# A change to a kernel

A Trainium2 kernel in raw Bass. Each change is traced through the code before it is run; then its result is given, and at the end why.

## The inputs

From the reference program:

~~~python
D_MODEL = 1024
BATCH = 1
SEQ = 1024
DEPTH = 2
GRID_W = 64
CTX_LEN = 256
N_MIXERS = 2
MIXER_MLA = 0
MIXER_CONV = 1
N_A = (DEPTH + 1) // 2
N_B = DEPTH // 2
MLA_HEADS = 8
Q_LORA = 384
KV_LORA = 128
NOPE_DIM = 128
ROPE_DIM = 64
V_DIM = 128
QK_DIM = NOPE_DIM + ROPE_DIM
ROPE_THETA = 10000.0
Q_BLOCK = 128
CONV_WIDTH = 31
FFN_DIM = 2816
FFN_CONV_WIDTH = 3
EPS = 1e-6
kernel_name = "hybrid_mla_conformer_dit_block"
_drawn_inputs = setup_inputs
def setup_inputs(seed: int = 0) -> dict:
    key = jax.random.key(seed)
    ks = iter(jax.random.split(key, 40))
    f32 = jnp.float32
    D = D_MODEL
    def nrm(shape, scale):
        return jax.random.normal(next(ks), shape, f32) * scale
    def gain(shape):
        return 1.0 + nrm(shape, 0.05)
    return {
        "x": nrm((BATCH, SEQ, D), 1.0),
        "c": nrm((BATCH, D), 1.0),
        "ctx": nrm((BATCH, CTX_LEN, D), 1.0),
        "c_ctx": nrm((D,), 1.0),
        "w_mod": nrm((DEPTH, D, 6 * D), 0.5 * D ** -0.5),
        "b_mod": nrm((DEPTH, 6 * D), 0.01),
        "g_pre_mix": gain((DEPTH, D)),
        "g_post_mix": gain((DEPTH, D)),
        "g_pre_ffn": gain((DEPTH, D)),
        "g_post_ffn": gain((DEPTH, D)),
        "mla_w_dqkv": nrm((N_A, D, Q_LORA + KV_LORA + ROPE_DIM), D ** -0.5),
        "mla_g_q": gain((N_A, Q_LORA)),
        "mla_w_uq": nrm((N_A, Q_LORA, MLA_HEADS * QK_DIM), Q_LORA ** -0.5),
        "mla_g_kv": gain((N_A, KV_LORA)),
        "mla_w_ukv": nrm((N_A, KV_LORA, MLA_HEADS * (NOPE_DIM + V_DIM)), KV_LORA ** -0.5),
        "mla_w_o": nrm((N_A, MLA_HEADS * V_DIM, D), (MLA_HEADS * V_DIM) ** -0.5),
        "cv_w_pw1": nrm((N_B, D, 2 * D), D ** -0.5),
        "cv_b_pw1": nrm((N_B, 2 * D), 0.01),
        "cv_w_dw": nrm((N_B, CONV_WIDTH, D), CONV_WIDTH ** -0.5),
        "cv_b_dw": nrm((N_B, D), 0.01),
        "cv_g_ln": gain((N_B, D)),
        "cv_b_ln": nrm((N_B, D), 0.01),
        "cv_w_pw2": nrm((N_B, D, D), D ** -0.5),
        "cv_b_pw2": nrm((N_B, D), 0.01),
        "ffn_w_up": nrm((DEPTH, D, 2 * FFN_DIM), D ** -0.5),
        "ffn_w_dw": nrm((DEPTH, FFN_CONV_WIDTH, 2 * FFN_DIM), FFN_CONV_WIDTH ** -0.5),
        "ffn_b_dw": nrm((DEPTH, 2 * FFN_DIM), 0.01),
        "ffn_w_down": nrm((DEPTH, FFN_DIM, D), FFN_DIM ** -0.5),
    }
def setup_inputs(seed=0):
    import zlib
    import numpy as np
    out = dict(_drawn_inputs(seed))
    spreads = {}
    factors = {'g_pre_mix': 3.317,
     'g_post_mix': 2.821,
     'g_post_ffn': 2.79,
     'mla_g_q': 8.0,
     'mla_g_kv': 3.296,
     'cv_b_pw1': 30.586,
     'cv_b_dw': 22.934,
     'cv_g_ln': 3.549,
     'cv_b_ln': 38.613,
     'cv_b_pw2': 28.891,
     'ffn_b_dw': 8.0}
    for name, (base, spread) in spreads.items():
        noise = np.random.default_rng([zlib.crc32(name.encode()), seed]).standard_normal(out[name].shape)
        drawn = base * np.exp(spread * noise) if base else spread * noise
        out[name] = jnp.asarray(drawn.astype(out[name].dtype))
    for name, factor in factors.items():
        out[name] = (out[name] * factor).astype(out[name].dtype)
    return out
~~~

## The kernel

This version passes the check below. Parts that the changes do not touch are left out, as marked.

~~~python
import math
from contextlib import ExitStack
import concourse.bass as bass
from concourse import mybir
P = 128
D = 1024
L = 1024
CTX = 256
KEYS = L + CTX
CB = D // P
HALF = 512
HEADS = 8
ROPE = 64
GRID_W = 64
NKB = KEYS // P
# ... lines 16 to 22 left out
U_DQKV, U_HEAD, U_WO = 0, 5, 13
# ... lines 24 to 42 left out
HALF_TAPS = TAPS // 2 + 1
PE_TAPS, PE_TAPS_LAST = 10, HALF_TAPS - 1
F_A, F_T, F_RT, F_ACCX, F_RAW, F_SQ, F_ACC, F_MD, F_END = 0, 8192, 10240, 11520, 11776, 13824, 15872, 16896, 19968
F_LATSQ = 5632
# ... lines 47 to 53 stand in the diff
X_RES, X_RES_LATE = (15872, 44544), 0
SIG, CONV_SUM, TAP_DIAGS, CONV_U, CONV_ACC = 8192, 10240, 15872, 28160, 31360
NEXT_H = (44544, 19968)
S_1, S_6, S_5, S_7, U_G, U_V, MAIN_T, SUMS = 0, 512, 1024, 1536, 2048, 3072, 4096, 6144
FIRST_T, FIRST_SUMS = 8192, (10240, 10752, 11264, SPARE)
PRODUCTS = (("gate", 0, "a"), ("s2", 1, "b"), ("s1", 2, "c"), ("s3", 3, "b"), ("gate", 4, "a"), ("s4", 5, "c"), ("val", 6, "b"))
BANKS = ({"a": 5, "c": 6, "b": 7}, {"a": 1, "c": 2, "b": 3})
def slot_of(u):
    return u if u < U_HEAD else (u - U_HEAD) % 2 if u < U_WO else (u - U_WO) % 4
# ... lines 63 to 87 left out
    at, count = {}, [0] * 4
# ... lines 89 to 93 left out
    for kind, n, slot in order:
        count[slot] += 1
        at[kind, n] = slot, 16 * count[slot]
    return at
LAND = landings()
def dn_landing(layer, d):
    s, before = d % 8, layer * (17 if d % 8 < 4 else 16)
# ... lines 101 to 124 left out
    for n, (b, half, c, k) in enumerate(order):
# ... lines 126 to 140 left out
    for n, (kind, what) in list(freed.items()):
        if kind == "add_next":
            freed[n] = freed[index[(*what, 1)]]
    before = {key: max([n + 1 for n, s in enumerate(stats[:stats.index(key)]) if s[2] == key[2]], default=0) for key in stats}
    return index, freed, sums, before
SQ_INDEX, SQ_FREED, SQ_SUMS, STAT_BEFORE = squares()
# ... lines 147 to 149 left out
        self.engine, self.sem, self.n, self.term = engine, sem, 0, 0
# ... lines 151 to 163 left out
def build(nc, xT, ctxT, units, modw, vecs, ident_d, fold_d, cs_d, outT):
    F32, F32R = mybir.dt.float32, mybir.dt.float32r
    ALU, ACT, AX = mybir.AluOpType, mybir.ActivationFunctionType, mybir.AxisListType
    MUL, ADD, SUB = ALU.mult, ALU.add, ALU.subtract
    xs_d = nc.dram_tensor("residual", (CB, P, L), F32, kind="Internal").ap()
    os_d = nc.dram_tensor("heads_out", (HEADS, P, L), F32, kind="Internal").ap()
    g_d = nc.dram_tensor("gated", (FB, P, L), F32, kind="Internal").ap()
    with ExitStack() as ctx:
        F, R = {}, {}
        for name, at, end in REGIONS:
            if at:
                with nc.sbuf_tensor(f"{name}_f32r", [P, end - at], F32R) as R[at]:
# ... lines 176 to 178 left out
        S = ctx.enter_context(nc.sbuf_tensor("small", [P, NC_SMALL], F32))
        ones = ctx.enter_context(nc.sbuf_tensor("ones", [P, P], F32))
        ident = ctx.enter_context(nc.sbuf_tensor("ident", [P, P], F32))
        PS = ctx.enter_context(nc.psum_tensor("psum", [P, 8 * HALF], F32))
        def sem(name):
            return ctx.enter_context(nc.semaphore(name))
        small_in, ctx_in, table_in = sem("small_in"), sem("ctx_in"), sem("table_in")
        x_in = [sem(f"x_in{s}") for s in range(CB // 2)]
        raw_in = [sem(f"raw_in{s}") for s in range(4)]
        dn_in = [sem(f"dn_in{s}") for s in range(8)]
        w_hi, w_lo = sem("w_hi"), sem("w_lo")
        mm_done, mm_free = sem("mm_done"), sem("mm_free")
        const_set = sem("const_set")
        sq_ready, sq_used = sem("sq_ready"), sem("sq_used")
        dq_in = [sem(f"dq_in{u}") for u in range(U_HEAD)]
        sums_out, std_ready, diag_ready, rt_out = sem("sums_out"), sem("std_ready"), sem("diag_ready"), sem("rt_out")
        rows_done, row_out, cols_out = sem("rows_done"), sem("row_out"), sem("cols_out")
        ctx_sq, ctx_added, kv_sq, shift_out, h_used, kr_turned, kr_folded = (
            sem("ctx_sq"), sem("ctx_added"), sem("kv_sq"), sem("shift_out"), sem("h_used"), sem("kr_turned"), sem("kr_folded"))
        silu_c = sem("silu_c")
        scale_in = [sem(f"scale_in{j}") for j in range(CB // 2)]
        shift_in = [sem(f"shift_in{k}") for k in range(CB)]
        mod_in = [sem(f"mod_in{s}") for s in range(2)]
        mod_acc, mod_mm, mod_out = sem("mod_acc"), sem("mod_mm"), sem("mod_out")
        ht_ready, h_act, h_hi, h_lo = sem("ht_ready"), sem("h_act"), sem("h_hi"), sem("h_lo")
        latent_in, mmx_done, lat_scaled, lat_hi, lat_lo = (
            sem("latent_in"), sem("mmx_done"), sem("lat_scaled"), sem("lat_hi"), sem("lat_lo"))
        pj_done, pj_free, pj_t, pj_hi, fold_done = sem("pj_done"), sem("pj_free"), sem("pj_t"), sem("pj_hi"), sem("fold_done")
        s_done, s_max, s_free, p_ready = sem("s_done"), sem("s_max"), sem("s_free"), sem("p_ready")
        tp_done, tp_hi, tp_lo, pt_free, o_free = sem("tp_done"), sem("tp_hi"), sem("tp_lo"), sem("pt_free"), sem("o_free")
        o_stored = [sem(f"o_stored{s}") for s in range(2)]
        blk_in = [sem(f"blk_in{k}") for k in range(CB)]
        y_out, sq_new, sq_added, sq_one = sem("y_out"), sem("sq_new"), sem("sq_added"), sem("sq_one")
        stat_sums, stat_std, stat_diag, stat_rt = sem("stat_sums"), sem("stat_std"), sem("stat_diag"), sem("stat_rt")
        y_scaled, x_new, x_pool, x_out, t_new, t_hi, t_lo, t_act, centred, mean_out, sq_pair = (
            sem("y_scaled"), sem("x_new"), sem("x_pool"), sem("x_out"), sem("t_new"), sem("t_hi"), sem("t_lo"), sem("t_act"), sem("centred"), sem("mean_out"), sem("sq_pair"))
        b_new, b_pool, b_hi, b_lo = sem("b_new"), sem("b_pool"), sem("b_hi"), sem("b_lo")
        s_new, s1_out, u_new, c22_new, c_new = sem("s_new"), sem("s1_out"), sem("u_new"), sem("c22_new"), sem("c_new")
        tap_mid, tap_g, tap_v, silu_g, g_new, g_out, g_hi, g_lo = (
# ... lines 218 to 223 stand in the diff
            return next(start for _, start, end in REGIONS if start <= at and at + n <= end)
        def f(at, n=L):
            start = region(at, n)
            return F[start][:, at - start:at - start + n]
        def r(at, n=L):
            start = region(at, n)
            return R[start][:, at - start:at - start + n]
        def A(k):
            return f(F_A + k * L)
        def h(k, part, half=None):
            at = R_H + part * CB * L + k * L
            return r(at) if half is None else r(at + half * HALF, HALF)
# ... lines 236 to 239 left out
        def hx(k, part):
            return r(R_G + part * CB * CTX + k * CTX, CTX)
        def raw(s):
            return f(F_RAW + s * L)
        def dq_raw(u):
            return f(F_RAW + u * L if u < 2 else F_MD + (u - 2) * L)
        def w(slot, part, at=0, n=L):
            base = R_W + slot * 2 * L if not isinstance(slot, int) or slot < 4 else R_KRW
            return r(base + part * L + at, n)
        def sq(n):
            return f(F_ACC) if n in (0, CB) else f((F_SQ if n < CB else F_LATSQ) + (n + 1) % 2 * L)
        def two(b):
            return PS[:, b * HALF:(b + 2) * HALF]
        def pair(m):
            return PS[:, (m % 2) * 2 * HALF:(m % 2 + 1) * 2 * HALF]
        def bank(b, n=HALF, at=0):
            return PS[:, b * HALF + at:b * HALF + at + n]
        RT_POST, RT_PRE, STAT = bank(1), bank(7), 3
        RT, RTX, RTKV = PS[:, 4 * HALF:6 * HALF], bank(6, CTX), PS[:, 2 * HALF:2 * HALF + KEYS]
        CQ, CKV, KRT = [f(F_A + k * L) for k in range(3)], f(3072, KEYS), f(4352, KEYS)
# ... lines 260 to 268 left out
        ODD_SUM = bank(2)
        def scale_w(k, n=1):
            return f(R_H + k * L, n * L)
# ... lines 272 to 278 stand in the diff
            return V[:, V_WDW + t * CB + i:V_WDW + t * CB + i + 1]
        def tap_sum(j, i):
            return S[:, C_WS + j * CB + i:C_WS + j * CB + i + 1] if j < HALF_TAPS - 1 else tap(TAPS - 1, i)
# ... lines 282 to 291 left out
        def half_unit(slot):
            return [[r(R_W + slot * L + part * HALF + k * P, P) for part in range(2)] for k in range(CB // 2)]
# ... lines 294 to 318 left out
            return A_half(k, 0) if b % 2 and half else f(X_RES[b % 2] + k * HALF, HALF)
        FOLD = f(F_ACCX, P)
        CS, ROPET, OST = f(F_SQ), [f(F_SQ + L + i * HALF, HALF) for i in range(2)], [f(F_ACC + i * HALF, HALF) for i in range(2)]
# ... lines 322 to 328 stand in the diff
            if not isinstance(value, int) or value > 0:
# ... lines 330 to 342 stand in the diff
        def head_of(par, i):
            c = (par + 1) // 2
            return (2 * i + c, c)
        def half_steps(step):
            step(0, 0, 0, turned=False, weighed=False)
            step(1, 1, 0, weighed=False)
# ... lines 349 to 351 left out
            step(16, 4, 3, scored=False)
            step(17, 5, 3, scored=False, turned=False)
        block = ctx.enter_context(nc.Block())
        @block.sync
        def _(sp):
            sp.dma_start(V[:, :], vecs).then_inc(small_in, 16)
            for j in range(CB // 2):
                sp.dma_start(scale_w(2 * j, 2).rearrange("p (k n) -> p k n", k=2),
                             modw[1, 2 * j:2 * j + 2].rearrange("k p n -> p k n")).then_inc(scale_in[j], 16)
            for u in range(2):
                sp.dma_start(dq_raw(u), units[u]).then_inc(dq_in[u], 16)
# ... lines 363 to 365 left out
            for k in range(CB):
                sp.dma_start(shift_w(k), modw[0, k]).then_inc(shift_in[k], 16)
            sp.dma_start(f(F_T, CB * CTX).rearrange("p (k n) -> p k n", k=CB), ctxT.rearrange("k p n -> p k n")).then_inc(ctx_in, 16)
            for u in range(2, U_HEAD):
                sp.dma_start(dq_raw(u), units[u]).then_inc(dq_in[u], 16)
            def load_unit(kind, n, u):
                slot = LAND[kind, n][0]
                sp.dma_start(raw(slot), units[u]).then_inc(raw_in[slot], 16)
            def load_units(first, last):
                for u in range(first, last):
                    wait(sp, w_lo, u - 1)
                    load_unit("unit", u, u)
            def load_up(layer, v):
                if v >= 4:
                    j, val = divmod(v - 4, 2)
                    sp.wait_ge(w_lo, W_FFN[layer] + (v - 3 if j < 3 else 6 + 7 * (j - 3) + 6 + val))
                load_unit(f"up{layer}", v, U_FFN[layer] + v)
            def load_residual(b, half):
                for k in range(CB):
                    src = xT if b == 0 else xs_d
                    sp.dma_start(x_res(b, half, k), src[k][:, half * HALF:(half + 1) * HALF]).then_inc(blk_in[k], 16)
            def store_x(b, half, k):
                if b == 3 and half and k % 2:
                    sp.wait_ge(x_pool, k // 2 + 1)
                else:
                    sp.wait_ge(x_new, 16 * b + CB * half + (k // 2 if b == 3 and half else k) + 1)
                dst = outT if b == 3 else xs_d
                sp.dma_start(dst[k][:, half * HALF:(half + 1) * HALF], A_half(k, half)).then_inc(x_out, 16)
            def store_g(layer, j):
                sp.wait_ge(g_new, FB * layer + j + 1)
                at = FIRST_T if j < 3 else MAIN_T
                sp.dma_start(g_d[j], f(at + L)).then_inc(g_out, 16)
            def load_down(layer, turn, j, gated):
# ... lines 399 to 401 left out
                else:
# ... lines 403 to 405 left out
                    if at % 2 or was % 2 == 0:
                        i = FB * at + (was if at % 2 else was // 2)
                        sp.wait_ge(w_lo, W_FFN[layer] + 139 + i + 1)
                    else:
                        sp.wait_ge(g_lo, 2 * FB * layer + FB * (at // 2) + was // 2 + 1)
                s, _, at = dn_landing(layer, d)
                if gated:
                    half = turn // 2
                    sp.wait_ge(g_out, 16 * (FB * layer + j + 1))
# ... lines 415 to 417 left out
                sp.dma_start(f(F_RAW + at, HALF), src).then_inc(dn_in[s], 16)
# ... lines 419 to 426 left out
            def ffn(layer, b):
# ... lines 428 to 440 left out
                for turn in range(4):
                    for j in range(FB):
# ... lines 443 to 449 left out
                        if turn == 1 and j == 4:
                            sp.wait_ge(mm_done, op_done(layer, MAIN - 1, 6))
                            sp.wait_ge(x_out, 16 * 16 * b)
# ... lines 453 to 457 left out
                        if turn == 3 and j == 15:
                            if b == 1:
                                sp.wait_ge(t_lo, T_BASE[1, 0] + CB)
# ... lines 461 to 470 stand in the diff
            sp.wait_ge(mod_mm, 11)
            sp.wait_ge(h_hi, 3 * CB)
            load_residual(0, 0)
            load_units(U_WO + 6, U_WO + 8)
            for v in range(2, 4):
                sp.wait_ge(w_lo, W_WO + 5 + v)
# ... lines 477 to 479 left out
            for q in range(4):
                sp.wait_ge(w_lo, W_FFN[0] + 139 + 3 * FB + 2 * q + 16)
# ... lines 482 to 484 left out
            for q in range(4, 2 * CB):
                sp.wait_ge(w_lo, W_PW1 + q - 3)
                load_unit("pw1", q, U_PW1 + q)
            for n in range(CB):
                sp.wait_ge(w_lo, W_PW1 + 2 * CB + n - 3)
                load_unit("pw2", n, U_PW2 + n)
            sp.wait_ge(conv_done, CB)
            sp.wait_ge(x_out, 16 * 32)
            load_residual(2, 0)
            for v in range(4):
                sp.wait_ge(w_lo, W_PW2 + 5 + v)
# ... lines 496 to 500 left out
            sp.wait_ge(x_out, 16 * 64)
            sp.wait_ge(g_out, 16 * 2 * FB)
        @block.gpsimd
        def _(pool):
# ... lines 505 to 508 left out
            for t in range(10):
                for k in range(2):
                    pool.dma_start(f(F_MD + k * L), modw[t + 2, k]).then_inc(mod_in[k], 16)
                acc = mod_acc_at(t)
                for k in range(CB):
# ... lines 514 to 518 left out
                    else:
                        chain(pool.tensor_scalar(part, part, S[:, C_SC + 2 * k:C_SC + 2 * k + 1], 1.0, MUL, MUL))
                        add = pool.tensor_tensor(acc, acc, part, ADD)
# ... lines 522 to 528 left out
            def add_square(b, half, c, k):
# ... lines 530 to 534 left out
                if k == 1:
                    if STAT_BEFORE[b, half, c]:
                        pool.wait_ge(stat_sums, STAT_BEFORE[b, half, c])
                    first = ring(SQ_INDEX[b, half, c, 0])
                else:
                    pool.wait_ge(sq_added, n_added[0])
                    first = acc
# ... lines 542 to 567 left out
            def ffn(layer, b):
                pool.wait_ge(b_new, 8 * layer + 4)
                pool.wait_ge(t_lo, T_BASE[b - 1, 1] + CB)
                for k in range(4):
                    pool.tensor_tensor(A_half(k, 1), A_half(4 + k, 1), A_half(k, 1), SUB).then_inc(b_pool, 1)
# ... lines 573 to 575 left out
                for k in range(4):
                    pool.tensor_tensor(A_half(4 + k, 0), A_half(4 + k, 0), A_half(4 + k, 1), SUB).then_inc(b_pool, 1)
# ... lines 578 to 608 left out
        def _(act):
            n_h, n_stat, n_square = [0], [0], [0]
            def copy(out, in_, scale=1.0):
                return act.activation(out, in_, ACT.Copy, scale=scale)
            def raw_count(u):
                return 16 * ((u - U_HEAD) // 2 + 1)
            def split(u):
                if u < U_HEAD:
                    act.wait_ge(dq_in[u], 16)
                    src = dq_raw(u)
                else:
                    act.wait_ge(raw_in[(u - U_HEAD) % 2], raw_count(u))
# ... lines 621 to 628 stand in the diff
            def square_full(n, src):
                wait(act, sq_used, n - 2 if n < CB else n - 3)
                act.activation(sq(n), src, ACT.Square).then_inc(sq_ready, 1)
            def std(at, width, n, sums, b=7):
                act.wait_ge(sums_out, sums)
                act.activation(S[:, C_STD:C_STD + n], bank(b, n, at), ACT.Sqrt, scale=1.0 / width,
# ... lines 635 to 639 left out
            act.dma_start(ident[:, :], ident_d).then_inc(small_in, 16)
# ... lines 641 to 644 left out
            for u in range(2):
                split(u)
            for k in range(CB):
                act.wait_ge(x_in[k // 2], 16)
                square_full(k, A(k))
                if k == 3:
                    act.wait_ge(rows_done, 1)
                    copy(ROWS[0:2, 0:HALF], PS[0:2, 0:HALF]).then_inc(row_out, 1)
# ... lines 653 to 655 left out
            copy(ROWS[0:2, 0:HALF], PS[0:2, 0:HALF]).then_inc(row_out, 1)
            act.wait_ge(shift_out, 1)
            for k in range(CB):
                h_parts(A(k), h(k, 0), S[:, C_MOD + k:C_MOD + k + 1])
                if k == 4:
                    act.wait_ge(ctx_in, 16)
                    act.wait_ge(sq_used, CB - 1)
                    act.activation(f(F_SQ, CB * CTX), f(F_T, CB * CTX), ACT.Square).then_inc(ctx_sq, 1)
# ... lines 664 to 668 left out
            def latent(k):
                act.wait_ge(mm_done, M_DQKV + k + 1)
                copy(CQ[k], pair(k)).then_inc(mm_free, 1)
# ... lines 672 to 681 left out
            copy(CKV[:, 0:CTX], bank(6, CTX)).then_inc(latent_in, 1)
            copy(KRT[:, 0:CTX], bank(6, CTX, CTX)).then_inc(latent_in, 1)
            std(N_Q, QLORA_B * P, CB, 3)
            act.wait_ge(mm_done, M_DQKV + 4)
            copy(CKV[:, CTX:], pair(1)).then_inc(mm_free, 1)
# ... lines 687 to 689 left out
            act.activation(f(F_T, KEYS), CKV, ACT.Square).then_inc(kv_sq, 1)
            std(N_KV, P, NKB, 4)
            for k in range(QLORA_B):
                act.wait_ge(lat_scaled, k + 1)
                act.wait_ge(h_used, k + 1)
                copy(r(R_CQ + k * L), CQ[k]).then_inc(lat_hi, 1)
            act.wait_ge(lat_scaled, QLORA_B + 1)
            copy(r(R_CKV, KEYS), CKV).then_inc(lat_hi, 1)
            def piece_hi(head, par, i, first=False):
                kind, start, width = PIECES[i]
                if kind == "qr":
                    act.wait_ge(fold_done, 2 * head + (start // HALF + 1))
                else:
# ... lines 703 to 715 stand in the diff
                act.activation(Pt(par, s), PS[:, 0:KEYS], ACT.Exp, bias=S[:, C_NM + c:C_NM + c + 1], scale=SCALE,
                               accum_out=S[:, C_RS + c:C_RS + c + 1]).then_inc(s_free, 1)
            def tp_copy(n, par, kb):
                kbn = NKB * par + kb
# ... lines 720 to 736 stand in the diff
                    if turns:
                        tp_copy(n - 1, par - 1, turns.pop(0))
                    if scored:
                        exps(n, par, s)
# ... lines 741 to 755 stand in the diff
                    for k in (5, 6):
                        heads_back(k)
            def heads_back(k):
                for half in range(2):
                    act.wait_ge(o_stored[half], 16 * k + 32)
                act.dma_start(A(k), os_d[k]).then_inc(blk_in[k], 16)
            def head_hi(k):
                act.wait_ge(blk_in[k], 16)
                copy(h(k, 0), A(k)).then_inc(h_hi, 1)
            piece_hi(0, 0, 0, True)
            act.wait_ge(kr_folded, 1)
            copy(r(R_KR, CTX), bank(5, CTX)).then_inc(lat_hi, 1)
            act.wait_ge(kr_folded, 2)
            copy(r(R_KR + CTX), pair(0)).then_inc(lat_hi, 1)
# ... lines 770 to 784 left out
            def unit_hi(kind, n, at, sem_, free):
                slot, landed = LAND[kind, n]
                act.wait_ge(raw_in[slot], landed)
                act.wait_ge(sem_, free)
                copy(r(at), raw(slot)).then_inc(w_hi, 1)
            def square(src, b, half, c, k, **bias):
# ... lines 791 to 793 left out
                if n >= 4:
                    kind, count = SQ_FREED[n - 4]
                    act.wait_ge({"add": sq_added, "one": sq_one, "pair": sq_pair, "stat": stat_sums}[kind], count)
# ... lines 797 to 803 left out
            def y_block(b, half, k, src, bias=None):
                if bias is None:
                    square(src, b, half, "y", k)
                    copy(A_half(k, half), src).then_inc(y_out, 1)
# ... lines 808 to 860 left out
            def ffn(layer, b):
# ... lines 862 to 888 left out
                def op_hi(p, i):
                    what = PRODUCTS[i][0]
                    if what in ("gate", "val"):
                        slot, landed = LAND[f"up{layer}", 2 * p + 6 + (what == "val")]
# ... lines 893 to 1092 left out
        def _(dve):
            n_norm, n_h, n_diag, n_rt, n_stat = [0], [0], [0], [0], [0]
            chain = Chain(dve, dve_chain)
            def split(u):
                hi, lo = (r(mixer_at(u - U_WO) + part * L) if u >= U_WO else w(slot_of(u), part) for part in range(2))
                dve.wait_ge(w_hi, u + 1)
                src = dq_raw(u) if u < U_HEAD else raw((u - U_HEAD) % 2)
                dve.tensor_tensor(lo, src, hi, SUB).then_inc(w_lo, 1)
            def add_square(n):
                first = n in (1, CB + 1)
# ... lines 1103 to 1162 left out
            dve.tensor_copy(ROWS[0:2, HALF:L], PS[0:2, HALF:L]).then_inc(row_out, 1)
# ... lines 1164 to 1172 left out
            dve.tensor_tensor(f(F_ACCX, CTX), f(F_SQ, CTX), f(F_SQ + CTX, CTX), ADD).then_inc(ctx_added, 1)
# ... lines 1174 to 1192 left out
            spread(NKB)
            rt_here()
            dve.scalar_tensor_tensor(out=CKV, in0=CKV, scalar=V[:, V_GKV:V_GKV + 1], in1=RTKV,
                                     op0=MUL, op1=MUL).then_inc(lat_scaled, 1)
            def latent_low(at, n, src, part):
                dve.tensor_tensor(r(at + part, n), src, r(at, n), SUB).then_inc(lat_lo, 1)
# ... lines 1199 to 1203 left out
            latent_low(R_CKV, KEYS, CKV, KEYS)
            dve.wait_ge(table_in, 32)
            dve.wait_ge(mm_done, M_DQKV + 5)
            dve.tensor_tensor(KRT[:, CTX:], pair(0), CS, MUL).then_inc(kr_turned, 1)
            def turn_rotary(head, i):
                kind, start, width = PIECES[i]
# ... lines 1210 to 1228 stand in the diff
                chain(dve.reduce_max(S[:, C_MX + c:C_MX + c + 1], PS[:, 0:KEYS], AX.X))
                dve.tensor_scalar(S[:, C_NM + c:C_NM + c + 1], S[:, C_MX + c:C_MX + c + 1], -SCALE, None, MUL).then_inc(s_max, 1)
            def scales(n, par, s):
# ... lines 1232 to 1235 left out
            def tp_sub(n, par, kb):
                kbn = NKB * par + kb
                dve.wait_ge(tp_hi, NKB * n + (kb + 1))
                at = R_PT + (kbn % 4) * L
                dve.tensor_tensor(r(at + HALF, HALF), bank(3 + kbn % 2), r(at, HALF), SUB).then_inc(tp_lo, 1)
# ... lines 1241 to 1244 left out
            def head_lo(k):
                dve.wait_ge(h_hi, n_h[0] + k + 1)
                dve.tensor_tensor(h(k, 1), A(k), h(k, 0), SUB).then_inc(h_lo, 1)
            def step(n, par, i, scored=True, turned=True, weighed=True):
# ... lines 1249 to 1254 stand in the diff
                            head_lo(s - 1)
                    turns = list(TURNS[s]) if turned else []
                    if scored:
                        maxes(n, par, s)
                        if s == 0 and par == 2:
                            mod_add(3 * i + 2, 3 * CB * i + 2 * CB, CB)
                        if s == 0 and par == 4:
                            mod_add(3 * i + 4, 3 * CB * i + 3 * CB, 2 * CB)
# ... lines 1263 to 1270 stand in the diff
                    if turns:
# ... lines 1272 to 1282 stand in the diff
            latent_low(R_KR, CTX, bank(5, CTX), KEYS)
            dve.wait_ge(lat_hi, QLORA_B + 3)
            latent_low(R_KR + CTX, L, pair(0), KEYS)
            dve.wait_ge(lat_lo, QLORA_B + 3)
            for n, q in enumerate((2, 3, 1, 4)):
                piece_lo(0, 0, q, n + 1)
# ... lines 1289 to 1295 left out
            split(U_WO + 2)
            dve.wait_ge(pt_free, 4 + 16 * NKB)
            for k in range(3, 6):
                head_lo(k)
            split(U_WO + 3)
# ... lines 1301 to 1304 left out
            def unit_lo(kind, n, at):
                dve.wait_ge(w_hi, {"up0": W_FFN[0], "pw1": W_PW1, "pw2": W_PW2, "up1": W_FFN[1]}[kind] + n + 1)
                dve.tensor_tensor(r(at + L), raw(LAND[kind, n][0]), r(at), SUB).then_inc(w_lo, 1)
# ... lines 1308 to 1631 left out
        def _(pe):
            n_h, n_diag, n_stat, n_rt, n_mm = [0], [0], [0], [0], [M_WO]
            def three(out, w_parts, x_parts, first, last, continued=False):
                (wh, wl), (xh, xl) = w_parts, x_parts
                pe.matmul(out, wl, xh, start=first, stop=False, skip_group_check=continued)
                pe.matmul(out, wh, xl, start=False, stop=False, skip_group_check=continued)
                return pe.matmul(out, wh, xh, start=False, stop=last, skip_group_check=continued)
# ... lines 1639 to 1728 left out
            pe.wait_ge(w_lo, 5)
# ... lines 1730 to 1742 left out
            for k in range(CB):
                up_block(4, 4, 4, 0, k).then_inc(mm_done if k == CB - 1 else h_used, 1)
                if k == 1:
                    pe.wait_ge(kv_sq, 1)
                    col_sums(F_T, N_KV, True, True, NKB).then_inc(sums_out, 1)
                if k == 4:
                    spread(NKB, b=2)
            def key_fold():
                pe.wait_ge(table_in, 32)
                pe.wait_ge(latent_in, 2)
                pe.wait_ge(lat_scaled, QLORA_B)
                pe.matmul(bank(5, CTX), FOLD[0:ROPE, :], KRT[0:ROPE, 0:CTX], start=True, stop=True).then_inc(kr_folded, 1)
                pe.wait_ge(kr_turned, 1)
# ... lines 1756 to 1762 stand in the diff
                    pe.wait_ge(w_lo, head + (U_HEAD + 1))
                if first and i == 4:
                    pe.wait_ge(pj_free, 1)
                elif not first:
                    pe.wait_ge(pj_free, 10 * head + (i - 1))
# ... lines 1768 to 1778 stand in the diff
                    mm = three(out, [w(slot, p, 6 * P, P) for p in range(2)],
                               [r(R_CKV + p * KEYS + start, width) for p in range(2)], True, True)
                else:
                    for kb in range(QLORA_B):
                        if i == 0 and isinstance(head, int) and head == 0:
                            pe.wait_ge(lat_lo, kb + 1)
# ... lines 1785 to 1791 stand in the diff
                    if i == 1 and isinstance(head, int) and head == 0:
                        pe.wait_ge(table_in, 32)
                    pe.wait_ge(pj_t, 2 * head + (start // HALF + 1))
# ... lines 1795 to 1801 stand in the diff
                    pe.wait_ge(lat_lo, QLORA_B + 3)
                q = (par % 2) * HALF + s * P
                for at, width in KP:
                    three(PS[:, at:at + width], [r(R_Q + p * L + q, P) for p in range(2)],
                          [r(KS[(par // 2) % 2] + p * KEYS + at, width) for p in range(2)], True, False)
                    pe.matmul(PS[:, at:at + width], r(R_Q + 2 * L + q, P), r(R_KR + KEYS + at, width), start=False, stop=False)
                    mm = pe.matmul(PS[:, at:at + width], r(R_Q + 2 * L + q, P), r(R_KR + at, width), start=False, stop=True)
                mm.then_inc(s_done, 1)
            def turn(n, par, kb):
                kbn = NKB * par + kb
                if kb == 0:
                    pe.wait_ge(p_ready, 4 * n + 4)
                pe.wait_ge(tp_lo, NKB * n + (kb + 1))
                for s in range(4):
                    mm = pe.transpose(bank(3 + kbn % 2, P, s * P), Pt(par, s)[:, kb * P:(kb + 1) * P], ident[:, :])
                mm.then_inc(tp_done, 1)
            def weigh(n, par, kb, head):
                kbn = NKB * par + kb
# ... lines 1820 to 1854 stand in the diff
                            weigh(n - back, par - back, kb, 2 * i + (par - back) // 2)
                    if turns:
# ... lines 1857 to 1863 stand in the diff
                        fold(head, p)
            for p in FIRST_ORDER:
                for q in p:
                    piece(0, 0, q, 2 if q == 1 else None, True)
# ... lines 1868 to 1901 left out
            def mixer(b, w0, m0):
                x = halves(0)
                assert n_mm[0] == m0
                if b == 0:
                    for units, blocks in (((0, 1), range(CB - 1)), ((2, 3), range(CB - 1)), ((0, 1, 2, 3), (CB - 1,))):
                        for k in blocks:
                            pe.wait_ge(h_lo, n_h[0] + k + 1)
                            for n in units:
                                pe.wait_ge(w_lo, w0 + n + 1)
# ... lines 1911 to 2141 left out
    for hd in range(HEADS):
# ... lines 2143 to 2183 left out
~~~

## The check

Each version is built for the chip and then run in the instruction-level simulator with its race detector on. The run must end, and the outputs must be finite and agree with the reference within bounds. A version can fail by a data race, a semaphore race, a deadlock, NaN or inf, wrong values, a read of memory that it has not written, or a refusal by the build. The simulator fills memory that was never written with NaN and refuses most reads of bytes that still belong to an earlier tile. The race detector takes semaphore waits and drains, with what follows from them, as order. Queue order serves between TensorE's matmuls and transposes, except in the row-tile case below; on another engine it does not order a compute instruction's write after an earlier compute instruction's read, whatever the distance. It also counts as data races, when nothing orders them, two engines on one PSUM bank and 32-partition quadrant, reads included; two matmuls from different row tiles of one tiling mode into one bank and quadrant; and two Pool instructions in which different Q7 cores both read or both write the same 16 partitions, the cores being counted from each operand's start partition. A wait on an engine's compute instruction covers its earlier compute instructions. Most reads of SBUF or PSUM bytes last written under another tensor's name are refused, padding included.

## Change 1, to the kernel above

~~~diff
--- before.py
+++ after.py
@@ -47,7 +47,7 @@
 R_H, R_W, R_G = 19968, 36352, 44544
 R_MOD0, R_KRW = 44544, 50688
 R_CQ, R_K0, R_V0, R_V1, R_K1, R_PT, R_CKV, R_KR, R_Q = 19968, 26112, 28672, 31232, 33792, 40448, 44544, 47104, 49664
-SPARE = 52736
+SPARE, MOD_ACC = 52736, 10240
 REGIONS = (("low", 0, 15872), ("set", 15872, 19968), ("acts", 19968, 36352), ("weights", 36352, 44544), ("high", 44544, 53760))
 T_1, T_2, T_3 = 15872, 44544, 48640
 RING, ACC_Y, ACC_X, DIAG = 8192, 10240, 10752, 11264
@@ -218,6 +218,7 @@
             sem("tap_mid"), sem("tap_g"), sem("tap_v"), sem("silu_g"), sem("g_new"), sem("g_out"), sem("g_hi"), sem("g_lo"))
         sig_ready, u_ready, diag_in, start_in, taps_done, conv_done, conv_free, conv_sum = (
             sem("sig_ready"), sem("u_ready"), sem("diag_in"), sem("start_in"), sem("taps_done"), sem("conv_done"), sem("conv_free"), sem("conv_sum"))
+        ct_done, ct_hi, ct_lo, uv_hi, uv_lo, w_sum_hi = sem("ct_done"), sem("ct_hi"), sem("ct_lo"), sem("uv_hi"), sem("uv_lo"), sem("w_sum_hi")
         ws_ready, u_even, odd_in, odd_done = sem("ws_ready"), sem("u_even"), sem("odd_in"), sem("odd_done")
         dve_chain, pool_chain = sem("dve_chain"), sem("pool_chain")
         def region(at, n):
@@ -272,7 +273,7 @@
         def shift_w(k):
             return f(R_MOD0 + k * L)
         def mod_acc_at(t):
-            return f(SPARE) if t % 3 == 1 else f(F_MD + 2 * L)
+            return f(MOD_ACC) if t % 3 == 1 else f(F_MD + 2 * L)
         def conv_out(i):
             return bank(4 + i % 2)
         def tap(t, i):
@@ -322,7 +323,8 @@
         UO, UE, UV = [[f(CONV_U + (3 * s + n) * (HALF + 16), HALF + 16) for s in range(2)] for n in range(3)]
         TAP_E, TAP_O, TAP_V = [[f(CONV_ACC + (3 * s + n) * (HALF + 8), HALF + 1 if n == 0 else HALF) for s in range(2)] for n in range(3)]
         EVEN_2 = f(CONV_ACC + 4 * (HALF + 8), HALF + 1)
-        VS, KS = [R_V0, R_V1], [R_K0, R_K1]
+        KS = [R_K0, R_K1]
+        CT, CT_PS = R_V1, PS[:, 3 * HALF:3 * HALF + KEYS]
         def Pt(n, s):
             return f(F_A + ((n % 2) * 4 + s) * KEYS, KEYS)
         def wait(engine, s, value):
@@ -330,13 +332,25 @@
                 engine.wait_ge(s, value)
         KP = [(0, HALF), (HALF, HALF), (2 * HALF, CTX)]
         PIECES = [("q", 0, HALF), ("qr", 0, HALF), ("k", *KP[0]), ("k", *KP[2]), ("k", *KP[1]),
-                  ("q", HALF, HALF), ("qr", HALF, HALF)] + [("v", a, n) for a, n in KP]
-        PIECES_AT = [[5], [6], [7, 8], [9]], [[0], [1, 2], [3, 4], []]
+                  ("o", 0, HALF), ("q", HALF, HALF), ("qr", HALF, HALF), ("o", 0, CTX), ("o", CTX, CTX)]
+        HI_COUNT = (1, 2, 3, 4, 5, 5, 6, 7)
+        PIECES_AT = [[6], [7], [8, 9], []], [[0], [1, 2], [3, 4], [5]]
         TURNS = [[0, 1], [2, 3, 4], [5, 6], [7, 8, 9]]
         WEIGHS = [[7, 8, 9], [0, 1], [2, 3, 4], [5, 6]]
         def piece_at(kind, head, start, n, part):
-            base = VS[head % 2] if kind == "v" else KS[head % 2] if kind == "k" else {"q": R_Q, "qr": R_Q + 2 * L}[kind]
-            return r(base + part * (KEYS if kind in "vk" else L) + start, n)
+            base = KS[head % 2] if kind == "k" else {"q": R_Q, "qr": R_Q + 2 * L}[kind]
+            return r(base + part * (KEYS if kind == "k" else L) + start, n)
+        def value_w(slot, part, n):
+            return r(R_K0 + part * P, P) if isinstance(n, int) and n >= 2 * HEADS - 2 else w(slot, part, 7 * P, P)
+        def weighed_at(part, start=0, n=HALF):
+            return r(SPARE + part * HALF + start, n)
+        def active(p, n, scored, weighed):
+            return weighed if PIECES[p][0] == "o" else scored and not (isinstance(n, int) and n == 2 * HEADS - 1)
+        def counts(n, p):
+            steps = {(-1, 4): 2, (0, 7): 3, (1, 4): 2, (2 * HEADS - 2, 9): 6, (2 * HEADS - 1, 5): 3, (2 * HEADS, 9): 6}
+            return steps.get((n, p), 1) if isinstance(n, int) else 1
+        def out_head(par, i):
+            return 2 * i + (par - 2) // 2
         def piece_bank(i, width, first=False):
             return bank(1 + i if first and i in (2, 3) else 6 + i % 2, width)
         FIRST_ORDER = ((0,), (1, 2, 3), (4,))
@@ -461,10 +475,24 @@
                             else:
                                 sp.wait_ge(x_out, 16 * (16 * b + CB))
                             load_residual(b, 1)
-            load_units(U_HEAD, U_WO + 4)
+            def store_out(n):
+                head, half = n // 2, n % 2
+                sp.wait_ge(pj_free, 10 * (head + 1 + half) + (6 if half else 10))
+                sp.dma_start(os_d[head, :, half * HALF:(half + 1) * HALF], OST[half]).then_inc(o_stored[half], 16)
+            load_units(U_HEAD, U_HEAD + 2)
+            for hd in range(HEADS):
+                sp.wait_ge(uv_lo, hd + 1)
+                load_units(U_HEAD + hd + 2, U_HEAD + hd + 3)
+                if hd:
+                    store_out(2 * hd - 2)
+                    store_out(2 * hd - 1)
+            load_units(U_WO + 2, U_WO + 3)
             sp.wait_ge(pj_free, 10 * HEADS)
             for v in range(2):
                 load_up(0, v)
+            store_out(2 * HEADS - 2)
+            load_units(U_WO + 3, U_WO + 4)
+            store_out(2 * HEADS - 1)
             load_units(U_WO + 4, U_WO + 6)
             for half in range(2):
                 sp.wait_ge(o_stored[half], 16 * (HEADS + 1))
@@ -621,8 +649,8 @@
                     src = raw((u - U_HEAD) % 2)
                 if u == U_HEAD:
                     act.wait_ge(mm_done, M_DQKV + 1)
-                elif u == U_WO + 1:
-                    act.wait_ge(pj_done, 10 * HEADS)
+                elif u in (U_WO, U_WO + 1):
+                    act.wait_ge(pj_done, 10 * HEADS + 5 + (u == U_WO))
                 elif u >= U_WO + 2:
                     act.wait_ge(pt_free, 4 + 16 * NKB)
                 copy(r(mixer_at(u - U_WO), L) if u >= U_WO else w(slot_of(u), 0), src).then_inc(w_hi, 1)
@@ -703,13 +731,18 @@
                     act.wait_ge(pj_done, 10 * head + (i + 1))
                 src = piece_bank(i, width, first)
                 copy(piece_at(kind, par, start, width, 0), src).then_inc(pj_hi, 1)
-            def head_unit(head, c, i):
+            def head_unit(head, c, i, n):
+                if not isinstance(n, int) or n < 2 * HEADS - 2:
+                    next_unit(head, c, i)
+                act.wait_ge(pj_done, 10 * head + 6)
+                copy(value_w(c % 2, 0, n), raw(c % 2)[:, 7 * P:]).then_inc(uv_hi, 1)
+            def next_unit(head, c, i):
                 act.wait_ge(raw_in[(c + 1) % 2], 16 * i + raw_count(U_HEAD + c + 1))
                 if isinstance(head, int) and head == 0:
                     act.wait_ge(mm_done, M_DQKV + 2)
                 else:
                     act.wait_ge(pj_done, 10 * head)
-                copy(w((c + 1) % 2, 0), raw((c + 1) % 2)).then_inc(w_hi, 1)
+                copy(w((c + 1) % 2, 0, 0, 7 * P), raw((c + 1) % 2)[:, 0:7 * P]).then_inc(w_hi, 1)
             def exps(n, par, s):
                 act.wait_ge(s_max, 4 * n + (s + 1))
                 c = (par % 2) * 4 + s
@@ -720,17 +753,15 @@
                 act.wait_ge(tp_done, NKB * n + (kb + 1))
                 act.wait_ge(pt_free, NKB * n + (kb + 1))
                 copy(r(R_PT + (kbn % 4) * L, HALF), bank(3 + kbn % 2)).then_inc(tp_hi, 1)
-            def out_copy(n, par, head):
+            def out_copy(n, par, i):
                 act.wait_ge(pt_free, NKB * n + (4 + NKB))
-                half = par % 2
-                act.wait_ge(o_stored[half], 16 * head + 16)
-                copy(OST[half], bank(5)).then_inc(o_free, 1)
-                act.wait_ge(o_free, n + 2)
-                act.dma_start(os_d[head, :, half * HALF:(half + 1) * HALF], OST[half]).then_inc(o_stored[half], 16)
+                act.wait_ge(pj_done, 10 * (2 * i + par // 2) + (6 if par % 2 == 0 else 10))
+                copy(weighed_at(0), bank(5)).then_inc(w_sum_hi, 1)
             def step(n, par, i, scored=True, turned=True, weighed=True):
                 if isinstance(n, int) and n == 2 * HEADS:
                     for k in range(5):
                         heads_back(k)
+                    split(U_WO)
                     split(U_WO + 1)
                 for s in range(4):
                     turns = list(TURNS[s]) if turned else []
@@ -741,15 +772,18 @@
                     if turns:
                         tp_copy(n - 1, par - 1, turns.pop(0))
                     if s == 0 and weighed:
-                        out_copy(n - 2, par - 2, 2 * i + (par - 2) // 2)
+                        out_copy(n - 2, par, i)
                     head, c = head_of(par, i)
                     if turns:
                         tp_copy(n - 1, par - 1, turns.pop(0))
-                    if scored and not (isinstance(n, int) and n == 2 * HEADS - 1):
-                        for p in PIECES_AT[par % 2][s]:
+                    for p in PIECES_AT[par % 2][s]:
+                        if PIECES[p][0] != "o" and active(p, n, scored, weighed):
                             piece_hi(head, c, p)
+                    if isinstance(n, int) and n == 0 and s == 0:
+                        act.wait_ge(ct_done, 1)
+                        copy(r(CT, KEYS), CT_PS).then_inc(ct_hi, 1)
                     if scored and s == 1 and par % 2 == 0:
-                        head_unit(head, c, i)
+                        head_unit(head, c, i, n)
                     if isinstance(n, int) and n == 2 * HEADS:
                         head_hi(s)
                 if isinstance(n, int) and n == 2 * HEADS:
@@ -1210,19 +1244,28 @@
                 if kind == "qr":
                     dve.wait_ge(pj_done, 10 * head + (i + 1))
                     dve.tensor_tensor(ROPET[start // HALF], bank(6 + i % 2), CS[:, start:start + HALF], MUL).then_inc(pj_t, 1)
-            def piece_lo(head, par, i, first=None):
+            def piece_lo(head, par, i, first=None, n=-1):
                 kind, start, width = PIECES[i]
-                dve.wait_ge(pj_hi, 10 * head + (i + 1 if first is None else first + 1))
+                if kind == "o":
+                    dve.wait_ge(pj_done, 10 * head + (i + 1))
+                    half = int(i == 5)
+                    dve.wait_ge(o_stored[half], 16 * head - 16 * half)
+                    dve.tensor_copy(OST[half][:, start:start + width], piece_bank(i, width)).then_inc(pj_free, counts(n, i))
+                    return
+                dve.wait_ge(pj_hi, 7 * head + (HI_COUNT[i] if first is None else first + 1))
                 if kind == "qr":
                     below = piece_at(kind, par, start, width, 0)[ROPE:]
-                    dve.tensor_tensor(below, bank(6 + i % 2)[ROPE:], below, SUB).then_inc(pj_free, 1)
+                    dve.tensor_tensor(below, bank(6 + i % 2)[ROPE:], below, SUB).then_inc(pj_free, counts(n, i))
                 else:
                     dve.tensor_tensor(piece_at(kind, par, start, width, 1), piece_bank(i, width, first is not None),
-                                      piece_at(kind, par, start, width, 0), SUB).then_inc(pj_free, 1)
-            def head_unit(head, c):
-                dve.wait_ge(w_hi, U_HEAD + 2 + head)
+                                      piece_at(kind, par, start, width, 0), SUB).then_inc(pj_free, counts(n, i))
+            def head_unit(head, c, n):
                 other = (c + 1) % 2
-                dve.tensor_tensor(w(other, 1), raw(other), w(other, 0), SUB).then_inc(w_lo, 1)
+                if not isinstance(n, int) or n < 2 * HEADS - 2:
+                    dve.wait_ge(w_hi, U_HEAD + 2 + head)
+                    dve.tensor_tensor(w(other, 1, 0, 7 * P), raw(other)[:, 0:7 * P], w(other, 0, 0, 7 * P), SUB).then_inc(w_lo, 1)
+                dve.wait_ge(uv_hi, head + 1)
+                dve.tensor_tensor(value_w(c % 2, 1, n), raw(c % 2)[:, 7 * P:], value_w(c % 2, 0, n), SUB).then_inc(uv_lo, 1)
             def maxes(n, par, s):
                 c = (par % 2) * 4 + s
                 dve.wait_ge(s_done, 4 * n + (s + 1))
@@ -1249,6 +1292,7 @@
                 for s in range(4):
                     if isinstance(n, int) and n == 2 * HEADS:
                         if s == 0:
+                            split(U_WO)
                             split(U_WO + 1)
                         else:
                             dve.wait_ge(pt_free, 4 + 15 * NKB)
@@ -1263,8 +1307,8 @@
                     if turns:
                         tp_sub(n - 1, par - 1, turns.pop(0))
                     head, c = head_of(par, i)
-                    if scored and not (isinstance(n, int) and n == 2 * HEADS - 1):
-                        for p in PIECES_AT[par % 2][s]:
+                    for p in PIECES_AT[par % 2][s]:
+                        if active(p, n, scored, weighed):
                             turn_rotary(head, p)
                     if scored:
                         scales(n, par, s)
@@ -1272,11 +1316,17 @@
                         tp_sub(n - 1, par - 1, turns.pop(0))
                     if turns:
                         tp_sub(n - 1, par - 1, turns.pop(0))
-                    if scored and not (isinstance(n, int) and n == 2 * HEADS - 1):
-                        for p in PIECES_AT[par % 2][s]:
-                            piece_lo(head, c, p)
+                    if s == 0 and weighed:
+                        dve.wait_ge(w_sum_hi, n - 1)
+                        dve.tensor_tensor(weighed_at(1), bank(5), weighed_at(0), SUB).then_inc(o_free, 1)
+                    for p in PIECES_AT[par % 2][s]:
+                        if active(p, n, scored, weighed):
+                            piece_lo(head, c, p, n=n)
+                    if isinstance(n, int) and n == 0 and s == 0:
+                        dve.wait_ge(ct_hi, 1)
+                        dve.tensor_tensor(r(CT + KEYS, KEYS), CT_PS, r(CT, KEYS), SUB).then_inc(ct_lo, 1)
                     if scored and s == 1 and par % 2 == 0:
-                        head_unit(head, c)
+                        head_unit(head, c, n)
             piece_lo(0, 0, 0, 0)
             turn_rotary(0, 1)
             dve.wait_ge(lat_hi, QLORA_B + 2)
@@ -1756,7 +1806,7 @@
                 for half in range(2):
                     mm = pe.matmul(bank(half), FOLD, KRT[:, CTX + half * HALF:CTX + (half + 1) * HALF], start=True, stop=True)
                 mm.then_inc(kr_folded, 1)
-            def piece(head, par, i, mods=None, first=False):
+            def piece(head, par, i, mods=None, first=False, outs=None, n=-1):
                 slot = par % 2
                 kind, start, width = PIECES[i]
                 if i == 0:
@@ -1768,11 +1818,12 @@
                 if mods is not None:
                     pe.wait_ge(mod_out, mods)
                 out = piece_bank(i, width, first)
-                if kind == "v":
-                    for b in range(width // P):
-                        at = start + b * P
-                        mm = three(out[:, b * P:(b + 1) * P], [r(R_CKV + p * KEYS + at, P) for p in range(2)],
-                                   [w(slot, p, 7 * P, P) for p in range(2)], True, True)
+                if kind == "o":
+                    back, done = outs
+                    if start == 0:
+                        pe.wait_ge(uv_lo, back + 1)
+                        pe.wait_ge(o_free, done)
+                    mm = three(out, [value_w((par - 1 - int(i == 5)) % 2, p, n) for p in range(2)], [weighed_at(p, start, width) for p in range(2)], True, True)
                 elif kind == "k":
                     if isinstance(head, int) and head == 0 and i == 2:
                         pe.wait_ge(lat_lo, QLORA_B + 1)
@@ -1785,7 +1836,7 @@
                         mm = three(out, [w(slot, p, (2 * kb + (kind == "qr")) * P, P) for p in range(2)],
                                    [r(R_CQ + (p * QLORA_B + kb) * L + start, width) for p in range(2)],
                                    kb == 0, kb == QLORA_B - 1)
-                mm.then_inc(pj_done, 1)
+                mm.then_inc(pj_done, counts(n, i))
             def fold(head, i):
                 kind, start, width = PIECES[i]
                 if kind == "qr":
@@ -1795,7 +1846,7 @@
                     pe.matmul(bank(6 + i % 2), FOLD, ROPET[start // HALF], start=True, stop=True).then_inc(fold_done, 1)
             def scores(n, par, s, head):
                 if s == 0:
-                    pe.wait_ge(pj_free, 10 * head + (7 if par % 2 else 5))
+                    pe.wait_ge(pj_free, 10 * head + (8 if par % 2 else 5))
                 if s or not (isinstance(n, int) and n == 0):
                     pe.wait_ge(s_free, 4 * n + s)
                 else:
@@ -1820,35 +1871,39 @@
                 pe.wait_ge(tp_lo, NKB * n + (kb + 3))
                 if kb == 0:
                     pe.wait_ge(o_free, n + 1)
-                    pe.wait_ge(pj_free, 10 * head + 10)
-                vs, pt = VS[(par // 2) % 2] + kb * P, R_PT + (kbn % 4) * L
-                mm = three(bank(5), [r(vs + p * KEYS, P) for p in range(2)], [r(pt + p * HALF, HALF) for p in range(2)],
+                    if isinstance(n, int) and n == 0:
+                        pe.wait_ge(ct_lo, 1)
+                pt = R_PT + (kbn % 4) * L
+                mm = three(bank(5), [r(CT + p * KEYS + kb * P, P) for p in range(2)], [r(pt + p * HALF, HALF) for p in range(2)],
                            kb == 0, kb == NKB - 1)
                 mm.then_inc(pt_free, 1)
             def step(n, par, i, scored=True, turned=True, weighed=True):
                 for s in range(4):
                     turns = list(TURNS[s]) if turned else []
-                    mods = None
+                    mods = {2: 2 * i + 3, 4: 2 * i + 4}.get(par) if s < 2 and scored else None
                     if scored:
                         scores(n, par, s, 2 * i + par // 2)
+                        if isinstance(n, int) and n == 0 and s == 0:
+                            for kb in range(NKB):
+                                mm = pe.transpose(CT_PS[:, kb * P:(kb + 1) * P], CKV[:, kb * P:(kb + 1) * P], ident[:, :])
+                            mm.then_inc(ct_done, 1)
                         if s == 0 and par == 2:
-                            pe.wait_ge(pj_free, 20 * i + 15)
+                            pe.wait_ge(pj_free, 20 * i + 16)
                             pe.wait_ge(mod_acc, 3 * i + 1)
                             mod_sums(mod_acc_at(0)).then_inc(mod_mm, 1)
-                            mods = 2 * i + 3
                         if s == 0 and par == 4:
-                            pe.wait_ge(pj_free, 20 * i + 25)
+                            pe.wait_ge(pj_free, 20 * i + 26)
                             pe.wait_ge(mod_acc, 3 * i + 3)
                             mod_sums(mod_acc_at(1)).then_inc(mod_mm, 1)
                             mod_sums(mod_acc_at(2), at=N_MOD + CB).then_inc(mod_mm, 1)
-                            mods = 2 * i + 4
                     if turns:
                         turn(n - 1, par - 1, turns.pop(0))
                     head, c = head_of(par, i)
-                    pieces = PIECES_AT[par % 2][s] if scored and not (isinstance(n, int) and n == 2 * HEADS - 1) else []
+                    pieces = [p for p in PIECES_AT[par % 2][s] if active(p, n, scored, weighed)]
+                    outs = (out_head(par, i), n)
                     for p in pieces:
                         if PIECES[p][0] == "qr":
-                            piece(head, c, p, mods)
+                            piece(head, c, p, mods if p % 2 else None, n=n)
                     back = 2 if s == 0 else 1
                     if weighed if s == 0 else turned:
                         for kb in WEIGHS[s]:
@@ -1857,7 +1912,7 @@
                         turn(n - 1, par - 1, turns.pop(0))
                     for p in pieces:
                         if PIECES[p][0] != "qr":
-                            piece(head, c, p, mods)
+                            piece(head, c, p, mods if p % 2 else None, outs=outs, n=n)
                     if turns:
                         turn(n - 1, par - 1, turns.pop(0))
                     for p in pieces:
~~~

### Trace

1. Hunks in order.
- Constants: `MOD_ACC = 10240` added.
- Six semaphores: `ct_done, ct_hi, ct_lo, uv_hi, uv_lo, w_sum_hi`.
- `mod_acc_at(t)` for t%3==1 moves from `SPARE` to 10240.
- `VS` goes; `CT = R_V1` (31232, 2*KEYS wide) and `CT_PS` (PSUM columns 1536..2815, banks 3 to 5) come.
- PIECES: the value pieces give way to "o" pieces at indices 5, 8 and 9; helpers `value_w`, `weighed_at`, `active`, `counts` and `out_head` are added.
- SP: unit loads are interleaved with `store_out` from OST.
- ACT: `split` waits; `head_unit` splits off the last 128 columns (`uv_hi`); `out_copy` writes `weighed_at(0)`; copy of CT.
- DVE: "o" copy to OST, low halves of weighed, value weights and CT.
- PE: transposes of CKV, "o" matmuls, counts, `mods` now chosen by piece parity.

2. Geometry. `CT` is 31232..33792, ending where R_K1 starts. `weighed_at` is 52736..53760, inside "high". Q ends at 49664+3*1024=52736, so nothing overlaps. The old t%3==1 accumulator in SPARE has moved away. This closes on the constants.

3. Does MOD_ACC collide? Pt ends at 8*1280=10240 and FOLD starts at 11520, so during attention 10240..11264 is free of both. F_RT = 10240 names the same bytes. Its users, and the Pool waits before t=1, are among the left-out lines, so nothing is concluded.

4. CT is set up at n=0, s=0. PE transposes into banks 3, 4 and 5 after `scores(0,...)`, which uses banks 0 to 2. Each 128-column output stays in one bank. ACT waits `ct_done` 1 and DVE waits `ct_hi` 1. `weigh` at n=0, kb=0 waits `ct_lo` 1 before it writes bank 5 and reads CT. The first turn, which writes bank 3, belongs to step 1: `scores(1,...)` there first waits s_free, which covers exps of step 0 and not the CT copies. Is bank 3 protected? In PE's step 1, pieces for head 1 follow; the wait before them does not concern the turn. However, PE's `scores(1, ..., s=0)` waits `pj_free` 8. Step 0 supplies the last three increments through `counts(0,7)=3` at s=1, and on DVE piece 7 follows the CT subtraction at s=0, which waited `ct_hi`. Closed.

5. Piece numbering. Step n has n=4i+par. `head_of` gives head n/2 on even steps and (n+1)/2 on odd ones. Piece 5 at step 2h-1 emits output step 2h-3, which is head h-2, second half. Pieces 8 and 9 at step 2h emit output step 2h-2, which is head h-1, first half. `out_head` agrees: n=2 gives 0, n=3 gives 0, n=14 gives 6.

6. Counts. (-1,4)=2 covers the absent piece 5. (0,7)=3 covers 8 and 9. (1,4)=2 covers piece 5. (14,9)=6 covers pieces 0 to 4 of step 15. (15,5)=3 covers 6 and 7 of step 16. (16,9)=6 covers 0 to 5. Each head gets 10, and the final total is 90. `pj_hi` gets 7 per head, and HI_COUNT gives 1..5, then 6 and 7 for pieces 6 and 7. These close.

7. Value weights, ordinary trip. At step 2h, s=1, `head_unit` writes slot h%2, columns 7P onward, after `pj_done` 10h+6. That covers piece 5 of step 2h-1, the last reader of head h-2's weights. "o" reads use `(par - 1 - int(i == 5)) % 2`: at n=4, c=2, pieces 8 and 9 read slot 1, which is head 1. At n=3, c=2, piece 5 reads slot 0, head 0. Correct. `uv_lo` for `back` is `back + 1`, also correct.

8. Last trips of the value weights. `value_w` returns `r(R_K0 + part * P, P)` whenever n is an int and `n >= 2 * HEADS - 2`, that is n>=14, and ignores its slot.
- Step 12, head 6: `head_unit(6, ..., n=12)` writes slot 0. `uv_lo` becomes 7.
- Step 14, head 7: `head_unit(7, ..., n=14)` at s=1 writes raw(1)'s value columns to R_K0 (26112..26368). `uv_lo` becomes 8.
- Step 14, s=2: PE pieces 8 and 9 have outs=(6, 14). They need head 6's weights, which are in slot 0, but `value_w(..., p, n)` with n=14 reads R_K0.
- Step 15, s=3: piece 5 has back=(15-2)//2=6 and reads R_K0 again.
Could step 14 belong to another head? `next_unit` is skipped from n=14 on and `counts` treats (14,9) as the last before missing pieces, both consistent with head 7. So three "o" pieces for head 6 address the wrong storage.

9. Is the step 14 read at least ordered against the writes? PE piece 8 waits `uv_lo` 7, already met at step 12; `o_free` 14, raised by DVE at s=0 of step 14; and `pj_free` 70+7=77, raised by DVE's piece 6 at s=0. The DVE write `tensor_tensor(value_w(c % 2, 1, n), ...)` and ACT's `copy(value_w(c % 2, 0, n), ...)` come at the end of s=1, after all of these. Other waits that PE passes by then:
- `scores(14, s=2)` waits s_free 58, raised by exps of s=1, issued before `head_unit` on ACT.
- `turn` waits tp_lo NKB*n+kb+1 even for the first turn, and `weigh` waits kb+3. The first turn can only pass if tp_lo starts ahead of the subtractions. With a start of 2, weigh kb=4 needs the subtraction of kb=4, which DVE does at s=1 before `head_unit`. A start of 0 would block turn 0, and a start of 1 would make weigh kb=4 need subtraction 5, whereas PE's own order (turn 6 waits tp_lo 7) then needs subtraction 5 too.

10. Correction to step 9: a start of 1 cannot be the case. Subtraction 5 follows `head_unit` on DVE, but weigh kb=1 at s=1 sits between turns: TURNS[1]=[2,3,4] and WEIGHS[1]=[0,1], ring of four; that fits either start. The start value itself is left out. With 2, two turns alternate over banks 3 and 4, as `bank(3 + kbn % 2)` requires. With 1, only one turn could be in flight, and the two-bank ring would have no use. The start of 2 is the reading that the ring supports, and then nothing orders the R_K0 read after the ACT and DVE writes.

11. If the read were ordered after them, head 6's first half would be projected with head 7's value weights, and step 15 does that in either case. The output for head 6 would be finite and wrong. R_K0 was written long before under the same f32r name, so no unwritten read arises.

12. The remaining places. The R_K0 overwrite after scores(13) closes on `pj_done` 76, whose piece 5 of step 13 follows the last scores. OST slots: DVE waits `o_stored[half]` before its copy, and `store_out` waits pj_free 10*(head+1+half)+6 or +10; for head 0, half 0, that is 20, the count after pieces 8 and 9 of step 2. `w_sum_hi` n-1 matches the n-1 `out_copy` calls made by step n. `weighed_at` is rewritten after pj_done of the preceding "o" piece: at n=3, 10*1+10=20. These close.

13. Weighing. The fault in `value_w` is certain as a wrong operand. On step 14 it is met first as a PE read of R_K0 that overlaps the ACT and DVE writes and is held only by `uv_lo` 7, where 8 would be needed. The race detector should report that before any comparison of values; wrong values are the fallback. MOD_ACC over F_RT is only a possible second race.

Verdict before the run: it fails with a data race (chance of passing: 6 in 100).

### Result

The version failed with a data race.

~~~text
RaceCondition: Single-core race (core 0)
READ(acts_f32r) without proper synchronization with prior op WRITE(acts_f32r) which is DVE instruction #576, but this READ is only synchronized with DVE instructions through #574.
Prior Instruction I-8015 : DVE TensorTensor wait:S[uv_hi]>=8 out=[dt.float32r@acts_f32r_set+6272:[[16384, 128], [1, 128]]] in=[dt.float32@low_set+13696:[[15872, 128], [1, 128]], dt.float32r@acts_f32r_set+6144:[[16384, 128], [1, 128]]] op=AluOpType.subtract  update:S[uv_lo]++1
Current Instruction I-13337 :  PE Matmult wait:S[o_free]>=14 out=[dt.float32@psum_set+3072:[[4096, 128], [1, 256]]] in=[dt.float32r@high_f32r_set+8192:[[9216, 128], [1, 256]], dt.float32r@acts_f32r_set+6272:[[16384, 128], [1, 128]]] start_tensor_calc=True stop_tensor_calc=False tile_size=(128, 128) tile_position=(0, 0) 
~~~

## Trying a fix

Step 8 of the trace found this fault. The DVE write with `uv_hi` 8 fills the low half at 19968 + 6272 = 26240, `R_K0` + P, for head 7. PE's piece 8 of step 14, `o_free` 14, width 256, needs head 6's weights in slot 0. A repair can let the slot select the storage.

~~~diff
--- before.py
+++ after.py
@@ -342,5 +342,5 @@
             return r(base + part * (KEYS if kind == "k" else L) + start, n)
         def value_w(slot, part, n):
-            return r(R_K0 + part * P, P) if isinstance(n, int) and n >= 2 * HEADS - 2 else w(slot, part, 7 * P, P)
+            return r(R_K0 + part * P, P) if slot == 1 and isinstance(n, int) and n >= 2 * HEADS - 2 else w(slot, part, 7 * P, P)
         def weighed_at(part, start=0, n=HALF):
             return r(SPARE + part * HALF + start, n)
~~~

From n = 14 on, `head_unit` passes slot 1, and so do the output pieces of steps 16 and 17, so head 7 stays in `R_K0`. Pieces 8 and 9 of step 14 and piece 5 of step 15 pass slot 0 and read head 6's weights, which `split(U_WO)` leaves alone until `pj_done` 86. The counts do not change. The main risk is the later write of `h(6, 0)` over `R_K0`, whose order after step 17 rests on left-out lines. Chance of passing: 84 in 100.

The patched version passed the check.

The run confirms that selecting by slot cures the fault: pieces 8 and 9 of step 14 and piece 5 of step 15 now read head 6's weights in slot 0. The patch adds no wait and gives up no part of the change. The forecast's risk of `h(6, 0)` over `R_K0` was a guess at left-out lines; the check found no race there. The patched version was not run on a chip.

## Why change 1 failed

A helper that picks storage must pick it by the data's owner. In the change, "o" pieces project the output of two steps earlier, so steps 14 and 15 still use head 6. `value_w` tested only the step number, so these pieces read `R_K0`, which head 7's value weights were filling, and piece 8 of step 14 did so with no wait for that write. Before the change, head 6's value weights were consumed by its own "v" pieces, and `weigh` waited `pj_free` 10 * head + 10; no later step read them.

A chip would be harmed (not run): the Trainium skill's overview says that engines synchronize only through semaphores, and by the code any order multiplies head 6 by something other than its own weights.

The trace in hindsight. Step 8 decided it, and step 9 narrowed it to piece 8.

Step 6 is false in two numbers. "(16,9)=6 covers 0 to 5": the six are piece 9 itself plus pieces 0 to 4 of step 17, since piece 5 runs there itself. "the final total is 90": it is 96, as `store_out(15)` waits for 10*(7+1+1)+6.

Step 4 is false where it says that `s_free` does not cover the CT copies. `scores(1, ...)` at s=0 waits for `s_free` 4, raised by the exps of step 0, s=3. These follow ACT's CT copy and wait for `s_max` 4, which DVE raises after its CT subtraction. Bank 3 is protected by that wait too, so the step's "Closed" stands.

Steps 9 and 10 inferred a `tp_lo` start of 2 from the two-bank ring; the line that sets it is left out. The message bears out the missing order, though it does not show that start. Step 3 left `MOD_ACC` over `F_RT` open; the patched version keeps that placement, so the check finds no race there.

To carry over. When a pipelined kernel moves an operand to another buffer for the last trips, through a helper that tests the step number, check on each of the last trips that a consumer running later gets the buffer into which the producer put that operand. A test of the consumer's own step number alone does not ensure this; here the patch tests the slot as well.
